# A change to a kernel

A Trainium2 kernel in Tile. Each change is traced through the code before it is run; then its result is given, and at the end why.

## The inputs

From the reference program:

~~~python
D_MODEL = 1024
BATCH = 1
SEQ = 1024
DEPTH = 1
DEC_BATCH = 1
DEC_SEQ = 32
PAST_LEN = 128
CHUNK = 64
MIX_WIDTH = D_MODEL
SB_WIDTH = MIX_WIDTH // 2
SB_HEADS = 8
SB_HEAD_DIM = SB_WIDTH // SB_HEADS
SB_BLOCK = 128
SB_SCALE = SB_HEAD_DIM ** -0.5
GLA_WIDTH = MIX_WIDTH - SB_WIDTH
GLA_HEADS = 4
GLA_KEY_WIDTH = GLA_WIDTH // 2
GLA_HEAD_K = GLA_KEY_WIDTH // GLA_HEADS
GLA_HEAD_V = GLA_WIDTH // GLA_HEADS
GLA_SCALE = GLA_HEAD_K ** -0.5
GATE_RANK = 16
GATE_TAU = 16.0
D_FF = ((8 * D_MODEL // 3 + 127) // 128) * 128
IN_WIDTH = 3 * SB_WIDTH + 2 * GLA_KEY_WIDTH + 2 * GLA_WIDTH + GATE_RANK
EPS = 1e-6
kernel_name = 'hymba_stickbreak_gla_macaron_stream_step'
_drawn_inputs = setup_inputs
def setup_inputs(seed: int = 0) -> dict:
    key = jax.random.key(seed)
    ks = jax.random.split(key, 32)
    def nrm(k, shape, scale):
        return jax.random.normal(k, shape, jnp.float32) * scale
    def gain(k, n):
        return 1.0 + nrm(k, (DEPTH, n), 0.05)
    return {
        'x_prompt': nrm(ks[0], (BATCH, SEQ, D_MODEL), 1.0),
        'x_sample': nrm(ks[1], (DEC_BATCH, DEC_SEQ, D_MODEL), 1.0),
        'cache_sb_k': nrm(ks[2], (DEPTH, DEC_BATCH, PAST_LEN, SB_HEADS, SB_HEAD_DIM), 1.0),
        'cache_sb_v': nrm(ks[3], (DEPTH, DEC_BATCH, PAST_LEN, SB_HEADS, SB_HEAD_DIM), 1.0),
        'state_gla': nrm(ks[4], (DEPTH, DEC_BATCH, GLA_HEADS, GLA_HEAD_K, GLA_HEAD_V), 0.5),
        'g_ffn1': gain(ks[5], D_MODEL),
        'w_ffn1_gate': nrm(ks[6], (DEPTH, D_MODEL, D_FF), D_MODEL ** -0.5),
        'w_ffn1_up': nrm(ks[7], (DEPTH, D_MODEL, D_FF), D_MODEL ** -0.5),
        'w_ffn1_down': nrm(ks[8], (DEPTH, D_FF, D_MODEL), D_FF ** -0.5),
        'g_mix': gain(ks[9], D_MODEL),
        'w_in': nrm(ks[10], (DEPTH, D_MODEL, IN_WIDTH), D_MODEL ** -0.5),
        'w_gate_up': nrm(ks[11], (DEPTH, GATE_RANK, GLA_KEY_WIDTH), GATE_RANK ** -0.5),
        'b_gate': nrm(ks[12], (DEPTH, GLA_KEY_WIDTH), 0.1),
        'g_q': gain(ks[13], SB_HEAD_DIM),
        'g_k': gain(ks[14], SB_HEAD_DIM),
        'g_sb_out': gain(ks[15], SB_HEAD_DIM),
        'g_gla_out': gain(ks[16], GLA_HEAD_V),
        'w_out': nrm(ks[17], (DEPTH, MIX_WIDTH, D_MODEL), MIX_WIDTH ** -0.5),
        'g_ffn2': gain(ks[18], D_MODEL),
        'w_ffn2_gate': nrm(ks[19], (DEPTH, D_MODEL, D_FF), D_MODEL ** -0.5),
        'w_ffn2_up': nrm(ks[20], (DEPTH, D_MODEL, D_FF), D_MODEL ** -0.5),
        'w_ffn2_down': nrm(ks[21], (DEPTH, D_FF, D_MODEL), D_FF ** -0.5),
        'g_final': gain(ks[22], D_MODEL),
    }
def setup_inputs(seed=0):
    import zlib
    import numpy as np
    out = dict(_drawn_inputs(seed))
    spreads = {}
    factors = {'g_q': 4.388, 'g_gla_out': 3.283, 'g_ffn2': 3.679}
    for name, (base, spread) in spreads.items():
        noise = np.random.default_rng([zlib.crc32(name.encode()), seed]).standard_normal(out[name].shape)
        drawn = base * np.exp(spread * noise) if base else spread * noise
        out[name] = __import__('jax').numpy.asarray(drawn.astype(out[name].dtype))
    for name, factor in factors.items():
        out[name] = (out[name] * factor).astype(out[name].dtype)
    return out
~~~

## The kernel

This version passes the check below. Parts that the changes do not touch are left out, as marked.

~~~python
from contextlib import ExitStack
import numpy as np
import concourse.bass as bass
import concourse.tile as tile
from concourse import mybir
F32 = mybir.dt.float32
F32R = mybir.dt.float32r
BF16 = mybir.dt.bfloat16
AF = mybir.ActivationFunctionType
ALU = mybir.AluOpType
PSUM = bass.MemoryType.PSUM
P = 128
D = 1024
KT = 8
FT = 22
SEQ = 1024
DEC = 32
PAST = 128
NB = SEQ // P
NR = SEQ + DEC
CW = 352
NCH = 3
EPS = 1e-6
def cs(c):
    return slice(c * CW, (c + 1) * CW)
class Ctx:
    pass
class Slots:
    def __init__(self, S):
        self.S, self.now, self.at = S, 0, {}
    def later(self, k, fn):
        self.at.setdefault(self.now + k, []).append(fn)
    def split(self, hi, lo, src, k, then=None):
        nc = self.S.nc
        self.later(k, lambda: nc.scalar.activation(hi, src, AF.Copy))
        self.later(k + 1, lambda: nc.vector.tensor_sub(lo, src, hi.bitcast(F32)))
        if then is not None:
            self.later(k + 2, then)
# ... lines 39 to 44 stand in the diff
    return w
def load_split(S, src, hi_pool, tag):
    nc = S.nc
# ... lines 48 to 50 left out
    split_to(S, w[:, 0], w[:, 1], raw)
# ... lines 52 to 58 left out
class Splits:
    def __init__(self, S, jobs, bufs):
        self.S, self.jobs, self.bufs = S, jobs, bufs
# ... lines 62 to 72 left out
def split_to(S, hi, lo, src, pool=False):
    nc = S.nc
    nc.scalar.activation(hi, src, AF.Copy)
    if pool:
        nc.gpsimd.tensor_sub(lo, src, hi.bitcast(F32))
    else:
        nc.vector.tensor_sub(lo, src, hi.bitcast(F32))
def mm3(nc, out, w, wsl, a, asl, first, last):
    nc.tensor.matmul(out, w[:, 0, wsl], a[:, 0, asl], start=first, stop=False)
    nc.tensor.matmul(out, w[:, 0, wsl], a[:, 1, asl], start=False, stop=False)
    nc.tensor.matmul(out, w[:, 1, wsl], a[:, 0, asl], start=False, stop=last)
def newton(S, t, y, v):
# ... lines 85 to 112 stand in the diff
        split_to(S, S.h[d][:, 0, cs(c)], S.h[d][:, 1, cs(c)], t, d % 2 == 1)
SW = 264
HALF = 2 * SW
def ss(j):
    return slice(j * SW, j * SW + SW)
PRODUCTS = {
# ... lines 119 to 121 left out
    7: ("S3", "T3", "c"),
    4: ("A22", "T4", "c"),
    5: ("S1", "T1", "d"),
# ... lines 125 to 131 stand in the diff
        self.S, self.g, self.pe = S, g, pe
        self.acc, self.st, self.y = {}, {}, {}
    def square(self, j, d):
        S, nc = self.S, self.S.nc
        x = S.x[d][:, ss(j)]
        if d == 0:
            if j in self.pe:
                self.st[j] = S.ps.tile([P, 2, 512], F32, name="st", tag="acc")[:, 0, :SW]
            else:
                self.acc[j] = S.tmp.tile([P, HALF], F32, name="acc", tag="s1")[:, :SW]
                nc.scalar.activation(self.acc[j], x, AF.Square)
                return
        sq = S.tmp.tile([P, HALF], F32, name="sq", tag="tc")[:, :SW]
# ... lines 145 to 149 left out
    def rms(self, j):
        S, nc = self.S, self.S.nc
        if j in self.pe:
            st = self.st[j]
        else:
            st = S.ps.tile([P, 2, 512], F32, name="st", tag="acc")[:, 0, :SW]
            nc.tensor.matmul(st, S.ones_d, self.acc[j], start=True, stop=True)
        if j % 2 == 0:
            self.y[j // 2] = S.tmp.tile([P, HALF], F32, name="rs_y", tag=f"u{2 + j // 2}", bufs=1)
        y = self.y[j // 2][:, ss(j % 2)]
        t = S.tmp.tile([P, HALF], F32, name="rs_t", tag="tc")[:, :SW]
        nc.scalar.activation(y, st, AF.Abs_reciprocal_sqrt, bias=S.eps)
        nc.scalar.activation(t, y, AF.Square)
        newton(S, t, y, st)
    def scale(self, j, d, stage=2):
        S, nc = self.S, self.S.nc
# ... lines 166 to 172 left out
        S, nc = self.S, self.S.nc
# ... lines 174 to 190 left out
class Rows:
    BLOCKS = [(0, P, 0, 0), (P, P, 0, 1), (2 * P, P, 1, 0), (3 * P, P, 1, 1), (4 * P, P, 1, 2), (5 * P, P, 2, 0), (6 * P, P, 2, 1)]
    BLOCKS += [(7 * P, P, 3, 0), (8 * P, DEC, 3, 1), (2 * P, SW - 2 * P, 0, 2)]
    QUARTERS = [(0, 1, 9), (2, 3, 4), (4, 5, 6), (6, 7, 8)]
    def __init__(self, S, src, pool):
        self.S, self.src = S, src
        self.at = [pool.tile([P, D], F32, name=f"rows{n}") for n in range(len(self.BLOCKS))]
        self.v, self.y = ([S.rows.tile([P, 3], F32, name=f"{n}{g}") for g in range(4)] for n in "vy")
        for g in (0, 3):
            S.nc.gpsimd.memset(self.v[g], 1.0)
# ... lines 201 to 206 left out
        _, rows, g, c = self.BLOCKS[n]
# ... lines 208 to 213 left out
        S, nc, n = self.S, self.S.nc, 3 if g < 2 else 2
# ... lines 215 to 225 left out
        S = self.S
# ... lines 227 to 232 left out
    def __init__(self, S, wg, wu):
        self.S = S
        self.src = [wg[0], wu[0], wg[1], wu[1]]
        self.raw, self.w, self.ps = {}, {}, {}
    def load(self, i):
        S = self.S
# ... lines 239 to 242 left out
        S, nc = self.S, self.S.nc
# ... lines 244 to 254 left out
        S = self.S
# ... lines 256 to 265 left out
    def product(self, j, i, among):
        S, nc = self.S, self.S.nc
        m = i % 2
        if i < 2:
            self.ps[m] = S.ps.tile([P, 2, 512], F32, name="acc_0", tag="acc")
        out = self.ps[m][:, i // 2, :SW]
        for k in range(KT):
            for n, (a, b) in enumerate(((0, 0), (0, 1), (1, 0))):
                nc.tensor.matmul(out, self.w[i](k, a), quarter(S, k, b, j), start=k == 0 and n == 0, stop=k == KT - 1 and n == 2)
            if k < len(among) and among[k] is not None:
                among[k]()
    def silu(self):
        S = self.S
# ... lines 279 to 281 left out
        S, nc = self.S, self.S.nc
# ... lines 283 to 298 left out
    def __init__(self, S, w, i, gate):
        self.S, self.src, self.i, self.gate = S, (w[2 * i], w[2 * i + 1]), i, gate
        self.acc, self.sg = {}, {}
        self.W = {}
        self.s1 = None
    def load(self):
        S = self.S
# ... lines 306 to 314 left out
        S, nc = self.S, self.S.nc
# ... lines 316 to 340 left out
    def product(self, p):
        S, nc = self.S, self.S.nc
        wn, bn, role = PRODUCTS[p]
        fresh = role not in self.acc
        if fresh:
            self.acc[role] = S.ps.tile([P, 2, 512], F32, name="acc_" + role, tag="acc")
        t, w, m = self.acc[role], self.W[wn], moving(S, bn)
        for s in range(2):
            for k in range(4):
                ks = slice(k * P, k * P + P)
                for n, (a, b) in enumerate(((0, 0), (0, 1), (1, 0))):
                    nc.tensor.matmul(
                        t[:, s, :SW], w[:, a, ks], m(k, b, s),
                        start=fresh and k == 0 and n == 0, stop=k == 3 and n == 2, skip_group_check=not fresh,
                    )
    def after(self, p):
        S, nc = self.S, self.S.nc
        A = {r: t[:, :, :SW] for r, t in self.acc.items()}
        two = lambda t: t.rearrange("p (s n) -> p s n", s=2)
        new = lambda tag, **k: two(S.tmp.tile([P, HALF], F32, name=tag, tag=tag, **k))
        if p == 1:
            self.c1 = new("s1")
            nc.scalar.activation(self.c1, A["a"], AF.Copy)
        elif p == 6:
            self.u2 = new("u2", bufs=1)
            nc.vector.tensor_add(self.u2, self.c1, A["b"])
        elif p == 7:
            self.u3 = new("u3", bufs=1)
            nc.vector.tensor_add(self.u3, self.u2, A["c"])
            if "d" in A:
                self.out(3, self.u3, A["d"])
        elif p == 5:
            if "c" in A:
                self.out(3, self.u3, A["d"])
        elif p == 2:
            self.out(0, None, A["a"])
        elif p == 4:
            self.out(2, self.u2, A["c"])
        elif p == 3:
            self.out(1, self.u2, A["d"])
    def out(self, q, u, ps):
        S, nc = self.S, self.S.nc
        two = lambda t: t.rearrange("p (s n) -> p s n", s=2)
        slot = lambda n: S.x[4 + q][:, n * HALF : n * HALF + HALF]
# ... lines 385 to 421 left out
        S = self.S
        S.n_kept = getattr(S, "n_kept", 0) + 1
# ... lines 424 to 427 left out
    steps = []
# ... lines 429 to 433 left out
    def __init__(self):
        self.q = []
    def __call__(self, first, second):
        first()
        self.q.append(second)
        if len(self.q) > 2:
            self.q.pop(0)()
# ... lines 441 to 443 left out
def first_pair(S, H, R, done, op, steps):
    nc = S.nc
    now = lambda hi, lo, src, k: split_to(S, hi, lo, src)
    prep = lambda p: steps[0].prep(p, nc.vector, now)
    new = lambda: S.ps.tile([P, 2, 512], F32, name="y", tag="acc")
    ahead = Ahead()
    scale = lambda j, d: ahead(lambda: H.scale(j, d, 0), lambda: H.scale(j, d, 1))
# ... lines 451 to 458 left out
            H.y[j // 2] = S.tmp.tile([P, HALF], F32, name="rs_y", tag=f"u{2 + j // 2}", bufs=1)
# ... lines 460 to 529 left out
            prep(6)
    ahead.flush()
    op.product(3, 1, [])
# ... lines 533 to 538 stand in the diff
        part("T4", k)
    ahead.flush()
    prep(4)
    steps[2].load()
def gate_up(S, H, op, steps, among, between, tail, xd, chores, R=None):
    N = len(steps)
    slots = S.slots = Slots(S)
    now = lambda hi, lo, src, k: split_to(S, hi, lo, src)
    E = mybir.EngineType
# ... lines 548 to 570 left out
    if R is None:
# ... lines 572 to 575 left out
        for p in (4, 3):
            prep(p)
        steps[2].load()
# ... lines 579 to 587 stand in the diff
            for back, name in FORMS[t % 2].get(n, ()):
                if t >= back:
                    steps[t - back].form(name)
            if t < N - 1:
                if p > 2:
                    steps[t + 1].prep(p, S.nc.gpsimd, slots.split)
# ... lines 594 to 602 left out
PAIRS = [(1, 2), (3, 4), (5, 6), (7, 8)]
PLAIN = (0, 1, 18, 19, 20, 21)
SPLIT = (18, 19)
class DownStep:
    def __init__(self, D, g, m):
        self.D, self.S, self.g, self.m = D, D.S, g, m
        self.odd = m % 2
    def first(self, raw, k):
        S, nc = self.S, self.S.nc
# ... lines 612 to 620 left out
        self.ws = S.wp.tile([P, 2, 1024], F32R, name="whl", tag="w")
# ... lines 622 to 624 left out
        S, nc = self.S, self.S.nc
# ... lines 626 to 635 left out
        S, nc = self.S, self.S.nc
        acc = {}
        x = [[S.x[2 * self.m + r][:, h * HALF : h * HALF + HALF].rearrange("p (s n) -> p s n", s=2) for h in range(2)] for r in range(2)]
        new = lambda tag, **k: S.tmp.tile([P, HALF], F32, name=tag, tag=tag, **k).rearrange("p (s n) -> p s n", s=2)
# ... lines 640 to 670 left out
class Down:
    def __init__(self, S, wd, done=None):
        self.S, self.src, self.done = S, wd, done
        h, X = S.h, S.X
        h0 = lambda d: h[d][:, :, :HALF]
        h1 = lambda d: h[d][:, :, HALF:]
        self.places = [
            [h0(0), h0(1), h0(2), h0(3), h1(0), h1(1), h1(2), h1(3)] + X[:6],
            X[6:] + [h0(4), h0(5), h0(6), h0(7), h1(4), h1(5), h1(6), h1(7)],
        ]
        self.tiles = S.h[:4] + S.XX[:2]
        self.ws = []
        self.steps = [DownStep(self, g, m) for g in range(len(PAIRS)) for m in range(4)]
        self.raw = {}
# ... lines 685 to 717 left out
        S = self.S
        last = len(PAIRS) - 1
        todo = [(lambda n=n: self.plain_tile(n)) for n in range(12)]
        at = {}
        for n, fn in enumerate(todo):
# ... lines 723 to 725 left out
        E = mybir.EngineType
        with S.tc.manual_schedule(engines={E.PE, E.DVE, E.Activation, E.Pool, E.SP}):
# ... lines 728 to 751 left out
    def plain_tile(self, n):
        S = self.S
        cols = slice(n % 2 * HALF, n % 2 * HALF + HALF)
# ... lines 755 to 760 left out
    def plain_slab(self, j):
        S = self.S
        w = S.wp.tile([P, 2, 1024], F32R, name="whl", tag="w") if j in (1, 5) else S.XX[2 + j - (j > 1)][:, :, :1024]
        if self.done is not None:
            S.nc.sync.dma_start(w.bitcast(F32), self.done[j])
        else:
            pool, name = (S.raw, "wraw") if j in (0, 1, 3, 5) else (S.raw2, "wraw2")
            raw = pool.tile([P, 1024], F32, name=name, tag=name)
# ... lines 769 to 789 stand in the diff
    for w, fn in items:
        fn()
        done += w
        while n < len(filler) and spent * total < cost * done:
# ... lines 794 to 799 stand in the diff
    nc = S.nc
    hold = {}
    def one(c, k):
        def go():
            if "w" not in hold:
                hold["w"] = load(S, src, S.wp, "w")
            if k == 0:
                hold[c] = S.ps.tile([P, CW], F32, name="pj", tag="acc")
# ... lines 808 to 838 left out
def means(S, sq, ones, groups, put, root=None):
    nc = S.nc
    hold = {}
# ... lines 842 to 845 left out
                hold["st"] = S.pst.tile([P, CW], F32, name="st", tag="st")
# ... lines 847 to 849 left out
                nc.tensor.matmul(out, hold["sq"][:, b * P : b * P + n], ones[:, :: P // groups], start=True, stop=True)
# ... lines 851 to 858 left out
    def __init__(self, S, t, ones, groups, g):
        self.S, self.t, self.ones, self.groups, self.g = S, t, ones, groups, g
    def stat(self, now=False):
        S = self.S
# ... lines 863 to 866 left out
        def put(r):
            self.r = r
            if self.groups > 1:
                f = P // self.groups
                wide = lambda t, r: (t.rearrange("p b (g f) -> p b g f", f=f), r.unsqueeze(3).broadcast_to([*r.shape, f]))
                spread = lambda t, r: S.nc.gpsimd.tensor_copy(*wide(t, r))
                if now:
                    spread = lambda t, r: S.nc.scalar.activation(*wide(t, r), AF.Copy, scale=-0.5)
                big = S.nbuf[1] if S.nbuf else S.big.tile([P, SEQ], F32, name="nR", tag="b")
                self.r = big[:, :SEQ].rearrange("p (b f) -> p b f", f=P)
                self.last = S.tmp.tile([DEC, 1, P], F32, name="nL", tag="nL", bufs=1)
                spread(self.r, r[:, :NB])
                spread(self.last, r[:DEC, NB:])
# ... lines 880 to 883 left out
        S, nc, t = self.S, self.S.nc, self.t
        ps = S.ptr.tile([P, 4, P], F32, name="tr", tag="tr")
# ... lines 886 to 896 left out
    return S.nbuf[0] if S.nbuf else S.big.tile([P, NR], F32, name="sqb", tag="f")
def rows_of(S, src, put):
    nc = S.nc
    def four(b0):
        def go():
            ps = S.ptr.tile([P, 4, P], F32, name="tr", tag="tr")
            for b in range(4):
                nc.tensor.transpose(ps[:, b], src()[:, (b0 + b) * P : (b0 + b + 1) * P], S.ident)
            put(b0, P, ps)
        return 3, go
    def last():
        ps = S.ptr.tile([P, 4, P], F32, name="tr", tag="tr")
        nc.tensor.transpose(ps[:DEC, 0], src()[:, SEQ:NR], S.ident)
        put(NB, DEC, ps[:DEC, 0:1])
    return [four(0), four(4), (1, last)]
HS = [slice(0, 64), slice(64, 128)]
# ... lines 913 to 918 left out
    G.lr = S.x[3][0:32]
# ... lines 920 to 937 left out
    def put(h):
        def cb(c, ps):
            if c == 0:
                vs.append(S.stage.tile([P, NR], F32, name="vs", tag="kf" if h == 0 else "vf"))
            nc.scalar.activation(vs[h][:, cs(c)], ps, AF.Copy)
        return cb
    return [proj(S, A["win2"][16 + 2 * hp + h], put(h)) for h in range(2)]
def gla_items(S, A, G, hp, vs):
    nc = S.nc
    qg, kg = S.x[4 + 2 * hp], S.x[5 + 2 * hp]
    E = lambda name: G.e.tile([P, NR], F32, name=name, tag="E")
    items = []
    T = Ctx()
    T.X = {}
    def logits(c):
        def go():
            if c == 0:
                T.B = G.one.tile([P, NR], F32, name="B", tag="B")
                T.a = E("absl")
            ps = S.pst.tile([P, CW], F32, name="plg", tag="st")
            nc.tensor.matmul(ps, G.wgu[:, hp * P : hp * P + P], G.lr[:, cs(c)], start=True, stop=True)
            nc.scalar.activation(T.a[:, cs(c)], ps, AF.Abs, bias=G.bg[:, hp : hp + 1])
            nc.vector.tensor_scalar(T.B[:, cs(c)], ps, G.bg[:, hp : hp + 1], 0.0, op0=ALU.add, op1=ALU.min)
            if c == NCH - 1:
                nc.scalar.activation(T.a, T.a, AF.Exp, scale=-1.0)
                nc.scalar.activation(T.a, T.a, AF.Ln, bias=1.0)
                nc.vector.tensor_sub(T.B, T.B, T.a)
                nc.vector.tensor_tensor_scan(T.B, G.reset, T.B, 0.0, op0=ALU.mult, op1=ALU.add)
                T.M = {6: level_operand(6), 5: level_operand(5)}
        return go
    def clear():
        T.AT = [G.one.tile([P, NB + 1, P], F32, name=f"AT{h}", tag=f"AT{h}") for h in range(2)]
# ... lines 970 to 1019 left out
    def put(h, b0, n, lv, mask, src):
        out = T.AT[h][:, b0 : b0 + n] if b0 < NB else T.AT[h][:DEC, NB : NB + 1, :DEC]
        rows, _, w = out.shape
        mask = G.masks[:rows, mask, :w]
        if lv is not None:
            out = out.rearrange("p b (g two t) -> p b g two t", two=2, t=1 << lv)[:, :, :, 1]
            mask = mask.rearrange("p (g two t) -> p g two t", two=2, t=1 << lv)[:, :, 1]
        nc.vector.copy_predicated(out, mask.unsqueeze(1).broadcast_to(list(out.shape)), src)
# ... lines 1028 to 1048 left out
    def products(lv):
        pr = E("pr")
        n = NR
        if lv is None:
            nc.vector.tensor_mul(pr, qg, kg)
        elif lv == 1:
            m4 = blk(T.M[1], NR, 2)
            for i in range(2):
                o = pr[:, i * NR // 2 : (i + 1) * NR // 2].rearrange("p (b t) -> p b t", t=2)
                nc.vector.tensor_mul(o, m4[:, :, 1], m4[:, :, 0, i : i + 1].broadcast_to([P, NR // 4, 2]))
        else:
            n = NR // 2
            b4, q4, k4 = (blk(t, NR, 1) for t in (T.B, qg, kg))
            o = pr[:, :n].unsqueeze(2)
            nc.vector.tensor_sub(o, b4[:, :, 1], b4[:, :, 0])
            nc.scalar.activation(pr[:, :n], pr[:, :n], AF.Exp, scale=1.0 / 16)
            nc.vector.tensor_mul(o, o, q4[:, :, 1])
            nc.vector.tensor_mul(o, o, k4[:, :, 0])
        T.X[lv] = []
        for h in range(2):
            x = G.e.tile([P, NR], F32R, name="X", tag="E")
            split_to(S, x[HS[h], :n], x[HS[1 - h], :n], pr[HS[h], :n])
            T.X[lv].append(x)
    def sums(lv, h, c0, n, b0, nb, mask):
        def go():
            ps = S.pz.tile([P, 512], F32, name="sm", tag="z")
# ... lines 1075 to 1089 left out
        T.qe, T.kb = qe, kb
# ... lines 1091 to 1093 left out
        nc.scalar.activation(kb, kb, AF.Exp, scale=1.0 / 16)
        nc.vector.tensor_mul(kb, kb, kg)
        nc.scalar.activation(qe, T.B, AF.Exp, scale=1.0 / 16)
        nc.vector.tensor_mul(qe, qe, qg)
        T.dec = G.one.tile([P, NB + 1], F32, name="dec", tag="dec")
        nc.scalar.activation(T.dec[:, :NB].unsqueeze(2), T.B[:, :SEQ].rearrange("p (b t) -> p b t", t=P)[:, :, P - 1 : P], AF.Exp, scale=1.0 / 16)
        nc.scalar.activation(T.dec[:, NB : NB + 1], T.B[:, NR - 1 : NR], AF.Exp, scale=1.0 / 16)
        T.kr = G.one.tile([P, NB + 1, P], F32, name="kr", tag="kr")
        T.st = [None] * (NB + 1)
        T.s0 = G.st.tile([P, P], F32, name="s0", tag="S")
        nc.sync.dma_start(T.s0, A["state"][hp])
    T.vr = None
    def put_v(h):
        def put(b0, rows, ps):
            if T.vr is None:
                T.vr = G.one.tile([P, NB + 1, 2, P], F32, name="vr", tag="vr")
            nc.scalar.activation(T.vr[:rows, b0 : b0 + ps.shape[1], h], ps, AF.Copy)
        return put
    def state(b):
        def go():
# ... lines 1114 to 1116 left out
            new = G.st.tile([P, P], F32, name="Sn", tag="S")
# ... lines 1118 to 1127 left out
    def outp(b0, n):
        def go():
            pss = pair("go")
            for b in range(b0, b0 + n):
# ... lines 1132 to 1135 left out
                s = None if b == 0 else T.st[b - 1] if b < NB else T.s0
                for h in range(2 if b else 0):
                    nc.tensor.matmul(outs[h], s[HS[h]], T.qe[HS[h], b * P : b * P + rows], start=False, stop=True)
            w = n * P if b0 < NB else DEC
            for h in range(2):
                nc.scalar.activation(S.x[4 + 2 * hp + h][:, b0 * P : b0 * P + w], pss[h][:, :w], AF.Copy)
# ... lines 1142 to 1157 stand in the diff
    items += last_levels(1) + last_levels(0)
    if not early:
        items += vt[0] + vt[1]
    items += rows_of(S, lambda: T.kb, lambda b0, rows, ps: nc.vector.tensor_copy(T.kr[:rows, b0 : b0 + ps.shape[1]], ps))
    items += [(2, state(b)) for b in range(NB + 1)]
    items += [(4 * n, outp(b0, n)) for b0, n in parts]
    return items
def sb_project(S, A, p, norms=()):
    nc = S.nc
    T = Ctx()
    q = T.q = S.x[p]
    T.k = T.v = None
# ... lines 1170 to 1186 left out
        T.rq = r
        T.rn = S.tmp.tile([P, NB + 1, 2], F32, name="rn", tag="rn")
# ... lines 1189 to 1201 left out
        T.sk = T.nk.stat()
# ... lines 1203 to 1205 left out
    fill = flat(pq + pk + pv)
    def done():
        nc.sync.dma_start(A["k"][p], T.k)
    fill.append((0, done))
    return T, fill
# ... lines 1211 to 1229 stand in the diff
            split_to(S, qh[a], ql[a], q[a])
            nc.sync.dma_start(qh[b].bitcast(F32), qh[a].bitcast(F32))
            nc.sync.dma_start(ql[b].bitcast(F32), ql[a].bitcast(F32))
            split_to(S, ks[a], ks[b], k[a])
    T.vs = None
    def put(dst, src):
        d4 = dst.rearrange("p b (f d) -> p b f d", d=64)
        split_to(S, d4[:, :, 0::3], d4[:, :, 1:3], src.rearrange("p b (h d) -> p b h d", d=64))
    def put_rows(b0, rows, ps):
# ... lines 1239 to 1254 stand in the diff
    n = av.shape[-1]
    t = S.tmp.tile([P, 256], F32, name="avt", tag="avt")
    nc.scalar.activation(t[a, :n], av[b], AF.Copy)
    nc.vector.tensor_add(out, t[a, :n], av[a])
class Block:
    def __init__(self, S, T, p, h, i):
        self.S, self.T, self.p, self.h, self.i = S, T, p, h, i
    def scores(self):
        S, T, h, i = self.S, self.T, self.h, self.i
        nc = S.nc
        L = (i + 1) * P
        qs = slice(i * P, L)
        f = S.big.tile([P, NR], F32, name="f", tag="f")
# ... lines 1268 to 1273 stand in the diff
            nc.tensor.matmul(z[:, :n], T.qh[h][:, qs], T.ks[h][:, s0 : s0 + n], start=True, stop=False)
            nc.tensor.matmul(z[:, :n], T.ql[h][:, qs], T.ks[h][:, s0 : s0 + n], start=False, stop=not last)
# ... lines 1276 to 1285 stand in the diff
        j = i // 2
        if i % 2 == 0 and k0 == 0:
            T.wt[self.h, j] = [S.wt.tile([P, 4, 2, 256], F32R, name="wt", tag="wt") for _ in range((2 * j + 5) // 4)]
        n4 = min(4, i + 1 - k0)
        ps = S.ptr.tile([P, 4, P], F32, name="tr", tag="tr")
        for b in range(n4):
            S.nc.tensor.transpose(ps[:, b], self.w[:, (k0 + b) * P : (k0 + b + 1) * P], S.ident)
# ... lines 1293 to 1296 left out
        S, T, h, j = self.S, self.T, self.h, self.i // 2
# ... lines 1298 to 1305 left out
class Sample:
    W = PAST + DEC
    def __init__(self, S, T, p):
        self.S, self.T, self.p = S, T, p
    def scores(self):
        S, T, W = self.S, self.T, self.W
        nc = S.nc
        z = S.pz.tile([P, 512], F32, name="zs", tag="z")
        f = S.tmp.tile([DEC, 2, W + 1], F32, name="fs", tag="fs", bufs=1)
        w = self.w = S.tmp.tile([DEC, 2, W], F32, name="ws", tag="ws", bufs=1)
# ... lines 1316 to 1331 left out
        S, w = self.S, self.w
        nc = S.nc
        ps = S.ptr.tile([P, 4, P], F32, name="tr", tag="tr")
# ... lines 1335 to 1341 left out
    def values(self):
        S, T = self.S, self.T
        nc = S.nc
        av = S.pav.tile([P, 256], F32, name="avs", tag="av")
        for h in range(2):
            o = av[:, h * DEC : h * DEC + DEC]
            hc, hw = slice(h * P, h * P + P), slice(h * DEC, h * DEC + DEC)
            for a in range(2):
                nc.tensor.matmul(o, T.vc[:, 0, hc], self.wc[:, a, hw], start=a == 0, stop=False)
# ... lines 1351 to 1366 stand in the diff
        if b.i % 2 == 1:
# ... lines 1368 to 1375 stand in the diff
            items.append((1, sm.values))
    items.append((1, late))
    return items
def out_group(S, parts, d, c):
    nc = S.nc
    ps = S.ps.tile([P, CW], F32, name="po", tag="acc")
    n = 4 * len(parts)
    for m in range(n):
        slabs, k0 = parts[m // 4]
        o = (m % 4) * 256 + (d % 2) * P
        mm3(nc, ps, slabs(d // 2), slice(o, o + P), S.h[k0 + m % 4], cs(c), m == 0, m == n - 1)
    xs = S.x[d][:, cs(c)]
    nc.vector.tensor_add(xs, xs, ps)
def body(tc, A):
    nc = tc.nc
    S = Ctx()
    S.nc = nc
    S.tc = tc
    def opener(es):
        return lambda name, bufs=1, **k: es.enter_context(tc.tile_pool(name=name, bufs=bufs, reuse_waits="tile", **k))
    xs = A["xs"]
    with ExitStack() as top:
        pool = opener(top)
        const = pool("const")
        S.eps = const.tile([P, 1], F32, name="eps")
# ... lines 1401 to 1403 left out
        S.ones_d = const.tile([P, P], F32, name="ones_d")
        nc.vector.memset(S.ones_d, 1.0 / D)
        gains = const.tile([P, 4, KT], F32, name="gains")
        consts = const.tile([P, 3, P], F32, name="consts")
        S.ident, S.ones64 = consts[:, 0], consts[:, 1]
        S.identb = const.tile([P, P], BF16, name="identb")
        S.maskb = const.tile([P, P], BF16, name="maskb")
        S.ones128 = const.tile([P, P], F32, name="ones128")
        nc.vector.memset(S.ones128, 1.0 / P)
        S.vec = const.tile([P, 4], F32, name="vec")
        S.mhalf = const.tile([P, 2 * NB + 2], F32, name="mhalf")
# ... lines 1415 to 1417 left out
        S.x = [xall[:, d] for d in range(KT)]
# ... lines 1419 to 1422 left out
        hp = pool("hp")
        S.h = [hp.tile([P, 2, NR], F32R, name=f"h{d}") for d in range(KT)]
        S.wp = pool("wp", 2)
        S.hidden, S.hid2, S.parts = A["hid"], A["hid2"], A["parts"]
# ... lines 1427 to 1444 left out
        def emit(fns):
            for fn in fns:
                fn()
# ... lines 1448 to 1454 left out
        with ExitStack() as es:
# ... lines 1456 to 1460 left out
            H = Halves(S, gains[:, 0], ())
# ... lines 1462 to 1493 left out
            down = downs[0]
            down.strassen(A["x"])
            inner.close()
            plain_pools(es)
            def mix_norm(c):
                norm_h(S, c, gains[:, 1])
                for d in (4, 5, 3, 6, 7, 0, 1, 2):
# ... lines 1501 to 1511 stand in the diff
            S.tmp = pool("tmp2", 2, side="right")
            S.ps = pool("psa", 2, space=PSUM)
# ... lines 1514 to 1517 left out
            with ExitStack() as eg:
# ... lines 1519 to 1537 left out
                T, fill = sb_project(S, A, 0)
# ... lines 1539 to 1555 left out
                def gated(c):
                    for k in (6, 7, 4, 5):
                        hi, lo = S.h[k][:, 0, cs(c)], S.h[k][:, 1, cs(c)]
                        o = S.x[k][:, cs(c)]
                        if k < 6:
                            o = lo.bitcast(F32)
                            nc.sync.dma_start(o, A["os"][k - 4][:, cs(c)])
                        split_to(S, hi, lo, o)
            with ExitStack() as eg:
                pool = opener(eg)
# ... lines 1566 to 1572 stand in the diff
                slabs = {}
                def slab_a(j):
                    if j not in slabs:
# ... lines 1576 to 1582 stand in the diff
                    else:
                        for k in (6, 7):
                            nc.sync.dma_start(S.x[k], xs[k])
                        def ready(k, c):
                            split_to(S, S.h[k][:, 0, cs(c)], S.h[k][:, 1, cs(c)], S.x[k][:, cs(c)])
                            if c == NCH - 1:
                                nc.sync.dma_start(S.x[k], xs[k])
                        def back(k):
                            S.nbuf = None
                            nc.sync.dma_start(S.x[k], xs[k])
                        order = [(d, c) for ds in ((6, 7), (4,), (5,), (0, 1, 2)) for c in range(NCH) for d in ds]
                        groups = [(12, lambda d=d, c=c: out_group(S, [(slab_a, 4)], d, c)) for d, c in order]
                        last_groups = groups[-5:]
                        st, tn = prev.stat(), prev.apply()
                        rd = [(1, lambda n=n: ready(n // 3, n % 3)) for n in range(9)]
# ... lines 1598 to 1609 stand in the diff
                for item, n in zip(prev.apply(), (slice(0, 512), slice(512, SEQ), slice(SEQ, NR))):
                    item[1]()
                    split_to(S, S.h[3][:, 0, n], S.h[3][:, 1, n], S.x[3][:, n])
                nc.sync.dma_start(S.x[3], xs[3])
        with ExitStack() as es:
            H = Halves(S, gains[:, 2], ())
            op = Opening(S, A["w2g"], A["w2u"])
            steps = gate_up_steps(S, A["w2g"], A["w2u"])
            def out_sub(ps, d, j, slabs_b, ms):
                for m in ms:
                    slabs, k0 = (lambda i: slabs_b[i], 0) if m < 4 else (slab_a, 4)
                    o = (m % 4) * 256 + (d % 2) * P
                    last = m == (7 if d == 3 else 3)
# ... lines 1623 to 1631 left out
            fill = []
            def outs():
                with ExitStack() as eo:
# ... lines 1635 to 1637 left out
                    last = lambda d: range(3, 8 if d == 3 else 4)
# ... lines 1639 to 1665 left out
            down = Down(S, A["w2d"], A["w2d2"])
            jobs = [(S.hidden[i], S.hid2[i]) for i in range(2)] + [(A["w2d"][16 + j], A["w2d2"][j]) for j in range(6)]
            splits = Splits(S, halves_of(jobs), (S.x[2], S.x[3]))
            def between(j, n):
                if j == 0 and n == 0:
                    emit(fill[:4])
                if j == 0 and n == 1:
                    H.rms(3)
                    emit(fill[4:])
                if j == 1 and n == 0:
                    emit(scales(H, 3))
                if j == 1 and n == 2:
                    emit(parts(H, "T1", "T3", "T2"))
            gate_up(S, H, op, steps, lambda j, n: [], between, down.head, xs, splits.plan)
# ... lines 1680 to 1696 stand in the diff
    ones64 = np.where(i[:, None] // 64 == i[None, :] // 64, 1.0 / 64, 0.0)
    causal = np.where(i[None, :] >= i[:, None], -1e30, 0.0)
    consts = np.stack([ident, ones64, causal], 1).astype(np.float32)
    reset = np.ones((P, NR), np.float32)
# ... lines 1701 to 1706 left out
def layouts(i):
    c = np.ascontiguousarray
    rows = lambda p, s: np.concatenate([p.reshape(SEQ, -1), s.reshape(DEC, -1)], 0)
    tiles = lambda w: c(w.reshape(KT, P, -1, P).transpose(2, 1, 0, 3)).reshape(-1, P, KT * P)
    def down(w):
        tile = lambda f, d: w[f * P : f * P + P, d * P : d * P + P]
        out = []
        for g in PAIRS:
            blocks = []
# ... lines 1716 to 1719 left out
        blocks = [w[f * P : f * P + P, m * 256 : m * 256 + 256] for m in range(4) for f in PLAIN]
# ... lines 1721 to 1746 left out
def kernel(**inputs):
# ... lines 1748 to 1757 left out
    A["w2d2"] = nc.dram_tensor("w2d_split", (6, P, 2, 1024), F32, kind="Internal").ap()
    A["parts"] = nc.dram_tensor("part_spill", (FT // 2 - 3, 7, P, 2, HALF), F32, kind="Internal").ap()
# ... lines 1760 to 1779 left out
~~~

## The check

Each version is built for the chip and then run in the instruction-level simulator with its race detector on. The run must end, and the outputs must be finite and agree with the reference within bounds. A version can fail by a data race, a semaphore race, a deadlock, NaN or inf, wrong values, a read of memory that it has not written, or a refusal by the build. The simulator fills memory that was never written with NaN and refuses most reads of bytes that still belong to an earlier tile. Tile gives a tile its slot at its first write; tiles of one tag take their slots in the order in which the code first writes them, while other ready work may be reordered; a deadlock over slots is found when the kernel is built. The race detector takes semaphore waits and drains, with what follows from them, as order. Queue order serves between TensorE's matmuls and transposes, except in the row-tile case below; on another engine it does not order a compute instruction's write after an earlier compute instruction's read, whatever the distance. It also counts as data races, when nothing orders them, two engines on one PSUM bank and 32-partition quadrant, reads included; two matmuls from different row tiles of one tiling mode into one bank and quadrant; and two Pool instructions in which different Q7 cores both read or both write the same 16 partitions, the cores being counted from each operand's start partition. A wait on an engine's compute instruction covers its earlier compute instructions. Most reads of SBUF or PSUM bytes last written under another tensor's name are refused, padding included.

## Change 1, to the kernel above

~~~diff
--- before.py
+++ after.py
@@ -39,6 +39,15 @@
     def run(self):
         for fn in self.at.pop(self.now, ()):
             fn()
+class Line:
+    def __init__(self):
+        self.q, self.now = [], 0
+    def __call__(self, fn):
+        self.q.append((self.now, fn))
+    def step(self, all=False):
+        while self.q and (all or self.q[0][0] < self.now):
+            self.q.pop(0)[1]()
+        self.now += 1
 def load_halves(S, src, pool, tag):
     w = pool.tile([P, 2, 1024], F32R, name="whl", tag=tag)
     S.nc.sync.dma_start(w.bitcast(F32), src)
@@ -85,28 +94,37 @@
     nc = S.nc
     nc.vector.scalar_tensor_tensor(t, v, S.eps, t, op0=ALU.add, op1=ALU.mult)
     nc.vector.scalar_tensor_tensor(y, t, -3.0, y, op0=ALU.add, op1=ALU.mult)
-def norm_stat(S, c):
+def norm_stat(S, cols, last=False):
     nc = S.nc
-    st = S.ps.tile([P, CW], F32, name="st", tag="acc")
+    n = cols.stop - cols.start
+    new = lambda name, tag, bufs: S.tmp.tile([P, CW], F32, name=name, tag=tag, bufs=bufs)[:, :n]
+    st = S.ps.tile([P, CW], F32, name="st", tag="acc")[:, :n]
     acc = None
     for d in range(KT):
-        sq = S.tmp.tile([P, CW], F32, name="sq", tag="sqx", bufs=2)
-        nc.scalar.activation(sq, S.x[d][:, cs(c)], AF.Square)
+        sq = new("sq", "sqx", 2)
+        nc.scalar.activation(sq, S.x[d][:, cols], AF.Square)
         if d == 0:
-            acc = S.tmp.tile([P, CW], F32, name="acc", tag="acc", bufs=1)
+            acc = new("acc", "acc", 1)
             nc.vector.tensor_copy(acc, sq)
-        else:
+        elif d < KT - 1 or not last:
             nc.vector.tensor_add(acc, acc, sq)
-    nc.tensor.matmul(st, S.ones_d, acc, start=True, stop=True)
-    y = S.tmp.tile([P, CW], F32, name="rs_y", tag="rsy", bufs=1)
-    t = S.tmp.tile([P, CW], F32, name="rs_t", tag="rst", bufs=1)
+    nc.tensor.matmul(st, S.ones_d, acc, start=True, stop=not last)
+    if last:
+        nc.tensor.matmul(st, S.ones_d, sq, start=False, stop=True)
+    y, t = new("rs_y", "rsy", 1), new("rs_t", "rst", 1)
     nc.scalar.activation(y, st, AF.Abs_reciprocal_sqrt, bias=S.eps)
     nc.scalar.activation(t, y, AF.Square)
-    newton(S, t, y, st)
-    return y
+    if not last:
+        newton(S, t, y, st)
+        return y
+    r = S.ps.tile([P, CW], F32, name="r", tag="acc")[:, :n]
+    nc.vector.scalar_tensor_tensor(t, st, S.eps, t, op0=ALU.add, op1=ALU.mult)
+    nc.vector.scalar_tensor_tensor(r, t, -3.0, y, op0=ALU.add, op1=ALU.mult)
+    nc.scalar.activation(t, r, AF.Copy)
+    return r, t
 def norm_h(S, c, g):
     nc = S.nc
-    r = norm_stat(S, c)
+    r = norm_stat(S, cs(c))
     for d in range(KT):
         t = S.tmp.tile([P, CW], F32, name="hf", tag="ta", bufs=3)
         nc.vector.scalar_tensor_tensor(t, S.x[d][:, cs(c)], g[:, d : d + 1], r, op0=ALU.mult, op1=ALU.mult)
@@ -125,7 +143,7 @@
     3: ("S4", "B22", "d"),
 }
 ORDER = (1, 6, 7, 5, 2, 4, 3)
-FIRST = {1: (1, 5, 6, 7, 2, 4, 3), 2: (1, 5, 2, 6, 7, 4, 3)}
+FIRST = (1, 5, 6, 7, 2, 4, 3)
 PARTS = [PRODUCTS[p][1] for p in ORDER]
 class Halves:
     def __init__(self, S, g, pe):
@@ -533,6 +551,8 @@
     prep(7)
     op.product(3, 3, [])
     op.store(3)
+    steps[0].product(1)
+    steps[0].after(1)
     for k in range(4):
         H.part("T3", k, 1)
     for k in range(4):
@@ -579,9 +599,10 @@
         fix()
     chores(slots)
     for t in range(N):
-        for n, p in enumerate(ORDER if t else FIRST[2 if R is None else 1]):
-            steps[t].product(p)
-            steps[t].after(p)
+        for n, p in enumerate(ORDER if t else FIRST):
+            if R is None or t or n:
+                steps[t].product(p)
+                steps[t].after(p)
             if R is not None and t == 0 and p == 7:
                 prep(3)
             slots.run()
@@ -769,21 +790,21 @@
             S.nc.sync.dma_start(raw, self.src[len(self.steps) + j])
             S.slots.split(w[:, 0], w[:, 1], raw, 3)
         self.ws.append(w)
-    def plain(self, after):
+    def plain(self, after, cols):
         S, nc = self.S, self.S.nc
         n = len(PLAIN)
-        for c in range(NCH):
+        for c, r in enumerate(cols):
             for d in range(KT):
-                pd = S.ps.tile([P, CW], F32, name="pd", tag="acc")
+                pd = S.ps.tile([P, CW], F32, name="pd", tag="acc")[:, : r.stop - r.start]
                 for i in range(n):
                     b = d // 2 * n + i
                     o = b % 4 * 256 + d % 2 * P
-                    mm3(nc, pd, self.ws[b // 4], slice(o, o + P), self.tiles[i], cs(c), i == 0, i == n - 1)
-                xs = S.x[d][:, cs(c)]
+                    mm3(nc, pd, self.ws[b // 4], slice(o, o + P), self.tiles[i], r, i == 0, i == n - 1)
+                xs = S.x[d][:, r]
                 nc.vector.scalar_tensor_tensor(xs, pd, 0.5, xs, op0=ALU.mult, op1=ALU.add)
                 if c and d == 1:
                     after(c - 1)
-def run(items, filler=()):
+def run(items, filler=(), line=None):
     total, cost = sum(w for w, _ in items), sum(c for c, _ in filler)
     filler = list(filler)
     done = spent = n = 0
@@ -794,6 +815,10 @@
             filler[n][1]()
             spent += filler[n][0]
             n += 1
+        if line is not None:
+            line.step()
+    if line is not None:
+        line.step(True)
     for _, fn in filler[n:]:
         fn()
 def proj(S, src, cb, load=load_halves):
@@ -1142,16 +1167,14 @@
         return go
     parts = ((0, 4), (4, 4), (8, 1))
     diag = last_levels(None)
-    items += [(1, logits(c)) for c in range(NCH)] + [(0, lambda: products(None)), (0, clear)]
-    if hp == 0:
-        items.append((20, lambda: None))
+    items += [(0, lambda: products(None))] + [(1, logits(c)) for c in range(NCH)] + [(0, clear)]
     vt = [rows_of(S, lambda h=h: vs[h], put_v(h)) for h in range(2)]
     early = hp == 1
     if early:
         items += vt[0] + vt[1]
     items += diag
     if not early:
-        items.append((20, lambda: None))
+        items.append((24, lambda: None))
     items += [(3, level6(b0)) for b0 in (0, 4)] + [(3, level5(b0)) for b0 in (0, 4, 8, 12)]
     for lv in range(4, 1, -1):
         items += [(2 * n, gram(lv, b0, n)) for b0, n in parts]
@@ -1211,19 +1234,25 @@
 def sb_operands(S, A, T, p):
     nc = S.nc
     q, k, v = T.q, T.k, T.v
-    T.qh, T.ql, T.ks = ([S.att.tile([P, NR], F32R, name=n, tag=n) for _ in range(2)] for n in ("qh", "ql", "ks"))
-    if p > 0:
+    def tiles():
+        T.qh, T.ql, T.ks = ([S.att.tile([P, NR], F32R, name=n, tag=n) for _ in range(2)] for n in ("qh", "ql", "ks"))
+    def later_q():
+        tiles()
         split_to(S, T.qh[1], T.ql[1], q)
         for t in (T.qh, T.ql):
             for h in range(2):
                 nc.sync.dma_start(t[0][HS[h]].bitcast(F32), t[1][HS[0]].bitcast(F32))
             nc.sync.dma_start(t[1][HS[0]].bitcast(F32), t[1][HS[1]].bitcast(F32))
+    def later_k():
         a, b = T.ks
         nc.scalar.activation(a, k, AF.Copy)
         nc.sync.dma_start(b[HS[0]].bitcast(F32), a[HS[1]].bitcast(F32))
         nc.vector.tensor_sub(b[HS[1]], k[HS[1]], a[HS[1]].bitcast(F32))
+    def last_k():
+        a, b = T.ks
         nc.vector.tensor_sub(a[HS[1]], k[HS[0]], a[HS[0]].bitcast(F32))
-    else:
+    def both():
+        tiles()
         for h in range(2):
             a, b = HS[h], HS[1 - h]
             qh, ql, ks = T.qh[h], T.ql[h], T.ks[h]
@@ -1239,16 +1268,18 @@
         if T.vs is None:
             T.vs = S.att.tile([P, NB + 1, 2 * P], F32R, name="vs", tag="vs", bufs=1)
         put(T.vs[:rows, b0 : b0 + ps.shape[1]], ps)
-    T.kc = S.att.tile([P, 2, PAST], F32R, name="kc", tag="kc", bufs=1)
-    T.vc = S.att.tile([P, 1, 2 * P], F32R, name="vc", tag="vc", bufs=1)
-    ck = S.tmp.tile([P, PAST], F32, name="ck", tag="ck", bufs=1)
-    nc.sync.dma_start(ck, A["ck"][p])
-    for h in range(2):
-        split_to(S, T.kc[HS[h], h], T.kc[HS[1 - h], h], ck[HS[h]])
-    cv = S.tmp.tile([P, P], F32, name="cv", tag="cv", bufs=1)
-    nc.sync.dma_start(cv, A["cv"][p])
-    put(T.vc, cv.unsqueeze(1))
-    return rows_of(S, lambda: v, put_rows)
+    def cached():
+        T.kc = S.att.tile([P, 2, PAST], F32R, name="kc", tag="kc", bufs=1)
+        T.vc = S.att.tile([P, 1, 2 * P], F32R, name="vc", tag="vc", bufs=1)
+        ck = S.tmp.tile([P, PAST], F32, name="ck", tag="ck", bufs=1)
+        nc.sync.dma_start(ck, A["ck"][p])
+        for h in range(2):
+            split_to(S, T.kc[HS[h], h], T.kc[HS[1 - h], h], ck[HS[h]])
+        cv = S.tmp.tile([P, P], F32, name="cv", tag="cv", bufs=1)
+        nc.sync.dma_start(cv, A["cv"][p])
+        put(T.vc, cv.unsqueeze(1))
+    steps = [later_q, later_k, last_k, cached] if p else [both, cached]
+    return steps, rows_of(S, lambda: v, put_rows)
 def av_sum(S, out, av, h):
     nc = S.nc
     a, b = slice(64 * h, 64 * h + 64), slice(64 - 64 * h, 128 - 64 * h)
@@ -1268,6 +1299,7 @@
         w = S.big.tile([P, SEQ], F32, name="w", tag="b")
         nc.gpsimd.memset(f[:, L : L + 1], 1.0)
         n = L if L <= 512 else L // 2
+        zs = []
         for s0 in range(0, L, n):
             z = S.pz.tile([P, 512], F32, name="z", tag="z")
             last = s0 + n == L
@@ -1276,10 +1308,14 @@
             if last:
                 nc.tensor.matmul(z[:, n - P : n], S.identb, S.maskb, start=False, stop=True)
             nc.scalar.activation(f[:, s0 : s0 + n], z[:, :n], AF.Sigmoid, scale=T.rn[:, i, h : h + 1])
-            nc.scalar.activation(w[:, s0 : s0 + n], z[:, :n], AF.Sigmoid, scale=T.rq[:, i, h : h + 1])
+            zs.append((s0, z))
         fr = f[:, 0:L][:, ::-1]
         nc.vector.tensor_tensor_scan(fr, fr, fr, 1.0, op0=ALU.mult, op1=ALU.bypass)
-        nc.vector.tensor_mul(w[:, :L], w[:, :L], f[:, 1 : L + 1])
+        def rest():
+            for s0, z in zs:
+                nc.scalar.activation(w[:, s0 : s0 + n], z[:, :n], AF.Sigmoid, scale=T.rq[:, i, h : h + 1])
+            nc.vector.tensor_mul(w[:, :L], w[:, :L], f[:, 1 : L + 1])
+        S.line(rest)
         self.w = w
     def turn(self, k0):
         S, T, i = self.S, self.T, self.i
@@ -1351,16 +1387,21 @@
             for a in range(2):
                 nc.tensor.matmul(o, T.vs[:DEC, NB, hc], self.wn[:, a, hw], start=False, stop=a == 1)
             av_sum(S, S.x[self.p][HS[h], SEQ:NR], o, h)
-def sb_items(S, A, T, p, vt):
+def sb_items(S, A, T, p, vt, steps=()):
     T.wt = {}
     blocks = [Block(S, T, p, h, i) for h in range(2) for i in range(NB)]
     sm = Sample(S, T, p)
     items = [(1, blocks[0].scores)] + vt[:1] + [(1, blocks[1].scores)] + vt[1:] + [(1, blocks[2].scores)]
     late = None
+    steps = list(steps)
     for n, b in enumerate(blocks):
         w = (b.i + 2) / 3
         for k0 in range(0, b.i + 1, 4):
             items.append((w, lambda b=b, k0=k0: b.turn(k0)))
+            if n + 2 >= len(blocks) and steps:
+                items.append((0, steps.pop(0)))
+        if n == 3:
+            items.append((1, sm.scores))
         if late is not None:
             items.append((w, late))
             late = None
@@ -1368,8 +1409,6 @@
             late = b.values
         if n + 3 < len(blocks):
             items.append((w, blocks[n + 3].scores))
-        if n == 2:
-            items.append((1, sm.scores))
         if n == 4:
             items.append((1, sm.turn))
         if n == 6:
@@ -1501,11 +1540,11 @@
                     nc.sync.dma_start(xs[d][:, cs(c)], S.x[d][:, cs(c)])
             G = Ctx()
             lr = gla_lowrank(S, A, G)
-            down.plain(mix_norm)
+            down.plain(mix_norm, [cs(c) for c in range(NCH)])
             q0, k0 = gla_qk(S, A, 0)
             run(q0[0])
             mix_norm(NCH - 1)
-            run(k0[0] + lr[0:1] + q0[1] + lr[1:2] + k0[1] + lr[2:3] + q0[2] + k0[2])
+            run(k0[0] + lr[0:1] + q0[1] + k0[1] + lr[1:2] + q0[2] + k0[2] + lr[2:3])
         with ExitStack() as es:
             pool = opener(es)
             S.stage = pool("stage", side="right")
@@ -1566,7 +1605,9 @@
                 S.att, S.big, S.wt = pool("att", 2), pool("big", 3), pool("wt", 3)
                 g1, g3 = gate(1), gate(3)
                 fills = [flat(gate(2)), flat(gate(0)), flat([g1[c] + g3[c] + [(0, lambda c=c: gated(c))] for c in range(NCH)])]
-                vt = sb_operands(S, A, T, 0)
+                steps, vt = sb_operands(S, A, T, 0)
+                emit(steps)
+                S.line = Line()
                 for d in (4, 5):
                     nc.sync.dma_start(A["os"][d - 4], S.x[d])
                 S.nbuf = [S.x[4], S.x[5]]
@@ -1576,7 +1617,10 @@
                         slabs[j] = load_halves(S, A["wo2"][j], S.wp, "w")
                     return slabs[j]
                 prev = norms[2]
+                E = mybir.EngineType
+                eg.enter_context(tc.manual_schedule(engines={E.PE, E.DVE, E.Activation, E.Pool}))
                 for p in range(4):
+                    steps, vn = (), None
                     if p < 3:
                         Tn, fill = sb_project(S, A, p + 1, [prev] + norms[3:] * (p == 1))
                         fill = fill + fills[p]
@@ -1598,12 +1642,18 @@
                         among = [st[:1], st[1:2], st[2:] + [(0, lambda: back(4))]] + [[r] for r in rd[:3]]
                         among += [tn[:1], tn[1:2], tn[2:] + [(0, lambda: back(5))], rd[3:4], rd[4:6]] + [[r] for r in rd[6:]]
                         fill = [x for n, g in enumerate(groups[:-5]) for x in [g] + (among[n] if n < len(among) else [])]
-                    items = sb_items(S, A, T, p, vt)
-                    run(items, fill)
+                    if p < 3:
+                        hold = {}
+                        def make(n, p=p, Tn=Tn, hold=hold):
+                            if n == 0:
+                                hold["s"], hold["v"] = sb_operands(S, A, Tn, p + 1)
+                            hold["s"][n]()
+                        steps = [lambda n=n, make=make: make(n) for n in range(4)]
+                    items = sb_items(S, A, T, p, vt, steps)
+                    run(items, fill, S.line)
                     prev = Norm(S, S.x[p], S.ones64, 2, S.vec[:, 2:3])
                     if p < 3:
-                        T = Tn
-                        vt = sb_operands(S, A, T, p + 1)
+                        T, vt = Tn, hold["v"]
                 st, g = prev.stat(True), last_groups
                 for item in (g[0], st[0], g[1], st[1], st[2], g[2], g[3], g[4]):
                     item[1]()
@@ -1680,17 +1730,24 @@
             down.strassen(xs)
             inner.close()
             plain_pools(es)
-            def final(c):
-                r = norm_stat(S, c)
-                for d in range(KT):
-                    t = S.x[d][:, cs(c)]
+            def final(j):
+                last = j == 3
+                r = norm_stat(S, ss(j), last)
+                r, r2 = r if last else (r, None)
+                for d in range(KT - last):
+                    t = S.x[d][:, ss(j)]
                     nc.scalar.activation(t, t, AF.Copy, scale=gains[:, 3, d : d + 1])
                 for d in range(KT):
-                    t = S.x[d][:, cs(c)]
-                    nc.vector.tensor_mul(t, t, r)
-                    nc.sync.dma_start(A["y"][d][:, cs(c)], t)
-            down.plain(final)
-            final(NCH - 1)
+                    t = S.x[d][:, ss(j)]
+                    if last and d in (2, 5):
+                        nc.gpsimd.tensor_mul(t, t, r2)
+                    elif last and d == KT - 1:
+                        nc.vector.scalar_tensor_tensor(t, t, gains[:, 3, d : d + 1], r, op0=ALU.mult, op1=ALU.mult)
+                    else:
+                        nc.vector.tensor_mul(t, t, r)
+                    (nc.scalar if last and d % 2 else nc.sync).dma_start(A["y"][d][:, ss(j)], t)
+            down.plain(final, [ss(j) for j in range(4)])
+            final(3)
 def constants():
     i = np.arange(P)
     ident = np.eye(P, dtype=np.float32)
~~~

### Trace

**1. Hunks in order.**
- `Line`: a deferred-call queue.
- `norm_stat`: takes a column slice; `last` adds a second matmul, a PSUM tile `r` (tag `acc`) and a copy `t`.
- `FIRST`: one order only.
- `first_pair`: issues `product(1)` and `after(1)` early; `gate_up` skips them there.
- `plain`: takes `cols`.
- `run`: takes `line`.
- `gla_items`: `products(None)` goes before the logits; spacers change from 20 and 20 to 24.
- `sb_operands`: cut into steps, issued near the end of the preceding pair.
- `scores`: defers the second sigmoid and the multiply.
- `sb_items`: runs steps; `sm.scores` moves from n==2 to n==3.
- Body: `lr` order; manual schedule on PE, DVE, Activation and Pool.
- `final`: four slices of 264, with some work on Pool and the scalar DMA queue.

**2. `Line` timing.** A call queued in item t carries `now`=t. `line.step()` at the end of t tests t < t, which is false, and sets `now` to t+1. At the end of t+1 the call runs. So `rest` is emitted one item later. At the end of `run`, `line.step(True)` empties the queue.

**3. Does a z tile come between `scores` and its `rest`?** This would matter under a fixed ACT order, because `rest` reads z while a later `scores` could need its slot. For L=1024, n=512 and two z tiles are held.
- Start: `blocks[0].scores` is followed by vt[0], `blocks[1].scores` by the other vt items, and `blocks[2].scores` by block 0's turn.
- Middle: `blocks[5].scores` closes n=2, then block 3's turn runs and its step emits rest(5). Only then comes `sm.scores`, which needs a z tile. At the old place it would have stood directly between the two; the move to n==3 removes that.
- n=4: `blocks[7].scores` is followed by `sm.turn`, which uses `ptr`.
- Last: `blocks[15].scores` at n=12 is followed by turn 13.

The printed fillers use `acc`, and the norm helpers use `st` and `tr`. No z allocation intervenes.

**4. Is `w` ready for its turn?** Block n+3 is scored after turn n, and its `rest` comes within the next item, at least two turns before its own turn. Live `w` tiles are n+1, n+2 and n+3, against `big` with 3. `f` is last read in `rest` and also has 3. `n` and `i` in the closure are locals of one call, and `zs` binds each z separately. The values are unchanged.

**5. Count of steps.** `n + 2 >= len(blocks)` holds for n=14 (i=6, k0=0,4) and n=15 (i=7, k0=0,4), which is four slots. For p+1>0 the list is `later_q, later_k, last_k, cached`, also four, so every step is popped. `make(0)` fills `hold["s"]` and `hold["v"]`, and `hold` and `Tn` are bound as defaults. For p=3 the steps are empty and `hold` is not read.

**6. Are the old operands finished when the new ones are written?** `qh`, `ql` and `ks` have two tiles in two slots each. The new `T.qh[1]` is written after block 14's first turn. The old tiles were last read by `blocks[15].scores` (n=12) and `sm.scores` (n=3), both emitted earlier. `kc` and `vc` have bufs=1; `sm.values` at n=6 is the last use of `vc`, and the new ones come at n=15. `vs` is first written by `put_rows` in the next run, after the last `late`.

**7. Are `Tn.k` and `Tn.v` written by then?** `sb_operands` captures them at block 14's first turn. The item weights are about 49 for turns, 21 for scores, 14 for values and 13 for the rest, near 97 in all. After that turn about 12 remain, so some 87% of the filler has run. The filler puts the projection first and a gate projection behind it. With three projections plus norms against one gate, the projection ends near 80%. For p=2 there are two gates behind it, so it ends earlier. The exact costs are left out; the printed order supports readiness, with modest margin.

**8. Does the fixed order deadlock over `wt`?** `wt` has 3 slots. At n=6, j=3 needs two tiles while j=2 holds two until `late`, which follows both turns. The turn with k0=4 therefore has ACT and DVE writes waiting for `late`'s matmuls. On PE its transposes go to `ptr`, then come the filler and `late`. PE stalls only if the filler needs an `acc` slot that blocked ACT or DVE work must release. Between that turn and `late` the filler amounts to roughly 10 cost units, while one printed group costs 12. About one `acc` tile is started, against `psa` with 2. At n=14, `later_k` stands between them and issues no PE work. The matmuls of `late` read j=2 tiles already written, so the wait ends.

**9. `gla_items`.** `products(None)` reads only `qg` and `kg`. `T.X = {}` precedes it. Its E tiles are pr, X, X; then absl, M6 and M5 follow. Formerly M6, M5, pr, X, X were live together; now pr is free before the operands, so the peak is no higher. The shorter spacer changes filler pacing at hp 0, but `vt` there still follows all levels.

**10. `first_pair`.** Product 1 was already first in `gate_up`. `H.part("T3", ...)`, T4 and prep 4 stood before it and now follow. Do its operands need T3? PRODUCTS shows T3 in 7 and T4 in 4; the entry for 1 is left out. The skip `R is None or t or n` drops exactly t=0, n=0. With R None the order 1, 5, 6, 7 makes role d exist at p=7, so `self.out(3, ...)` runs there, and at p=5 "c" is absent. Output 3 is written once.

**11. `norm_stat` with `last`.** `acc` covers d=0..6. The matmuls have start=True, stop=False, then start=False, stop=True on `sq` of d=7: one group, one tile, the full sum. `r` is fp32 in PSUM, and each DVE instruction has at most one PSUM input, as the Trainium skill's PSUM page requires. `t` is rewritten by ACT after DVE reads it, and Tile tracks that. Pool uses `r2`, which is in SBUF, so it does not touch PSUM.

**12. `final`.** 4×264 = 1056 covers NR. `range(KT - last)` scales d=0..6, and d=7 gets its gain in the `scalar_tensor_tensor`. `after(c-1)` gives 0, 1, 2 and then `final(3)`. 264 fits the 352-wide tiles and one bank. The scalar queue may issue a plain DMA.

**13. Weighing.** No fault is established. The riskiest new access is `later_k` reading `Tn.k`, closed by `fill = fill + fills[p]` together with the late `n + 2 >= len(blocks)`. Next is a slot deadlock from the manual order at `wt`. The forecast is a pass.

Verdict before the run: it passes the check (chance of passing: 77 in 100).

### Result

The version passed the check. It also gave the right result on a Trainium2 chip.

## Why change 1 passed

A near version deadlocked:

~~~text
DeadlockException: Deadlock detected!
Tile whl_10885 (needed by I-10886, InstDMACopy from kernel.py::53) is waiting for a slot of tag 'w' of pool 'wp' (bufs=2); all of that tag's slots are held by whl_10382, whl_10660.
Tile zs_10562 (needed by I-10566, InstMatmult from kernel.py::1356) is waiting for a slot of tag 'z' of pool 'psz' (bufs=2); all of that tag's slots are held by z_10548, z_10552.
If the tiles on a line above must be live at the same time, raise bufs= for their tag or give some of them another tag.
  line 1820, in kernel: with tile.TileContext(nc) as tc:
~~~

From that version to this one:

~~~diff
--- before.py
+++ after.py
@@ -1401,4 +1401,6 @@
             if n + 2 >= len(blocks) and steps:
                 items.append((0, steps.pop(0)))
+        if n == 3:
+            items.append((1, sm.scores))
         if late is not None:
             items.append((w, late))
@@ -1408,6 +1410,4 @@
         if n + 3 < len(blocks):
             items.append((w, blocks[n + 3].scores))
-        if n == 2:
-            items.append((1, sm.scores))
         if n == 4:
             items.append((1, sm.turn))
@@ -1619,5 +1619,5 @@
                 prev = norms[2]
                 E = mybir.EngineType
-                eg.enter_context(tc.manual_schedule(engines={E.PE, E.DVE, E.Activation, E.Pool, E.SP}))
+                eg.enter_context(tc.manual_schedule(engines={E.PE, E.DVE, E.Activation, E.Pool}))
                 for p in range(4):
                     steps, vn = (), None
~~~

The tightest place is the pair of `z` slots. `rest` now does the last reads of a block's z tiles, and `Line` emits it only at the end of the item after `scores`. For block 5, L is 768 and n is 384, so both slots stay held. In the near version `sm.scores` was that next item. Its zs matmul needed a slot, while the `rest` that frees one came later in the fixed Activation order. The message shows this: `zs_10562` waits and `z_10548` and `z_10552` hold both slots, very likely block 5's.

Under `if n == 3:` the item `sm.scores` comes after block 3's turn. `line.step()` at the end of that turn has already emitted block 5's `rest`, so the sigmoids can free both slots.

The message's other line, `whl_10885` waiting on tag 'w', is a weight load. It likely stalls because the readers of the two held tiles stand behind the blocked matmul. `E.SP` in the near version also fixed the order of loads, and this version drops it. No run separates the two edits, so whether the load order alone could deadlock is not run.

The trace in hindsight. The forecast was right, and step 3 decided it: it names block 5's `rest`, the old position of `sm.scores` and the move to n==3. One claim is too narrow: step 8 says that PE stalls only over an `acc` slot, though by step 3 the norm helpers in the filler take `st` and `tr` tiles, whose release can also stand behind the blocked ACT or DVE work. Recounted: item weights near 97 with 12.3 left after block 14's first turn, four step slots, 4×264 = 1056. Step 13 ranks `later_k` and then `wt` as riskiest, though the near run broke at z. Step 7's 80% and step 8's "roughly 10 cost units" are estimates over left-out fillers, and the claim in step 3 that fillers take no z tile rests partly on them too. Step 10 leaves product 1's operands open. The pass settles these doubts for this version, including the `wt` slots in step 8, and the chip gave the right result.

To carry over. When the last reader of a slot-limited tile is deferred by one item under a manual schedule, list the item that falls between and check whether it takes a tile of the same tag. Count the slots at the widest block, where one call holds all of them.
